# A change to a kernel

A Trainium2 kernel in Tile. Each change is traced through the code before it is run; then its result is given, and at the end why.

## The inputs

From the reference program:

~~~python
D_MODEL = 1024
BATCH = 1
SEQ = 256
DEPTH = 2
CHUNK = 64
HEAD_DIM = 64
N_HEADS_ATTN = 8
N_IDX_HEADS = 4
IDX_DIM = 64
TOPK_MAX = 256
Q_BLOCK = 64
N_HEADS_RET = 4
N_HEADS_MLSTM = 4
CONV_WIDTH = 4
ROPE_THETA = 10000.0
N_EXPERTS = 16
N_GROUPS = 4
EXPERTS_PER_GROUP = N_EXPERTS // N_GROUPS
TOP_K_EXPERTS = 2
D_FF_EXPERT = 256
LN_EPS = 1e-5
MIX_ATTN = N_HEADS_ATTN * HEAD_DIM
MIX_RET = N_HEADS_RET * HEAD_DIM
MIX_MLSTM = N_HEADS_MLSTM * HEAD_DIM
D_MIX = MIX_ATTN + MIX_RET + MIX_MLSTM
DEEPNORM_ALPHA = (2.0 * DEPTH) ** 0.25
DEEPNORM_BETA = (8.0 * DEPTH) ** -0.25
SPLIT_SIZES = (
    MIX_ATTN, MIX_ATTN, MIX_ATTN,
    N_IDX_HEADS * IDX_DIM, IDX_DIM, N_IDX_HEADS,
    MIX_RET, MIX_RET, MIX_RET, MIX_RET,
    MIX_MLSTM, MIX_MLSTM, MIX_MLSTM, MIX_MLSTM,
    N_HEADS_MLSTM, N_HEADS_MLSTM,
)
IN_PROJ_WIDTH = sum(SPLIT_SIZES)
SPLIT_OFFSETS = tuple(int(v) for v in np.cumsum((0,) + SPLIT_SIZES)[:-1])
SPLIT_POINTS = SPLIT_OFFSETS[1:]
~~~

The reference program's inputs, by name, type and shape:

~~~text
x: float32 [1, 256, 1024]
c: float32 [1, 1024]
positions: int32 [1, 256]
w_ada: float32 [2, 1024, 6144]
b_ada: float32 [2, 6144]
w_in: float32 [2, 1024, 3916]
i_bias: float32 [2, 4]
f_bias: float32 [2, 4]
conv_w: float32 [2, 4, 512]
conv_b: float32 [2, 512]
w_out: float32 [2, 1024, 1024]
ln_mix_g: float32 [2, 1024]
ln_mix_b: float32 [2, 1024]
w_router: float32 [1024, 16]
b_router: float32 [16]
w_gate: float32 [2, 16, 1024, 256]
w_up: float32 [2, 16, 1024, 256]
w_down: float32 [2, 16, 256, 1024]
ln_ffn_g: float32 [2, 1024]
ln_ffn_b: float32 [2, 1024]
~~~

## The kernel

This version passes the check below. Parts that the changes do not touch are left out, as marked.

~~~python
import math
from contextlib import ExitStack, nullcontext
import numpy as np
import concourse.bass as bass
import concourse.tile as tile
from concourse import mybir
from concourse.bass import ds
F32 = mybir.dt.float32
F32R = mybir.dt.float32r
BF = mybir.dt.bfloat16
I32 = mybir.dt.int32
U32 = mybir.dt.uint32
AF = mybir.ActivationFunctionType
OP = mybir.AluOpType
AX = mybir.AxisListType
P = 128
T = 256
D = 1024
KD = D // P
L = 2
E = 16
CAP = 64
EPS = 1e-5
ALPHA = (2.0 * L) ** 0.25
NEG = -1e30
HIDDEN = -3.0e38
TAKEN = -3.3e38
BEST = 3.0e38
WIDX = 332
WIN = (WIDX,) + (512,) * 7
AHEAD = 22
AHEAD_SPLIT = 400
NORM_FIRST = 4
DIRECT = 5
SP = ((3,), (3,))
DNS = ((7,), ())
LATE_ROWS = (False, True)
LATER = [{2: [(0, 5)], 6: [(0, 9), (1, 0), (1, 2)], 3: [(0, 6), (0, 7)], 5: [(0, 8)], 7: [(1, 3), (1, 1)], 1: [(0, 4)]}, {2: [(1, 5), (1, 8)], 6: [(1, 10), (1, 7), (1, 6)], 7: [(1, 9)]}]
EARLY = [[], [(1, 4)]]
LAST = [[(0, 10), (0, 11)], [(1, 11)]]
POOLED = [(1, 5), (0, 6), (0, 7)]
SLOT = {"ring": 1024, "X": 2048, "H": 2048, "O": 2048, "S": 2048, "P": 1024,
        "w": 512, "rope": 512, "sg": 512, "e": 512, "a": 512, "h": 256, "g0": 1024, "g1": 1024, "row": 1024}
BUFS = {"ring": 10, "X": 1, "H": 3, "O": 2, "S": 3, "P": 6,
        "w": 8, "rope": 4, "sg": 3, "e": 3, "a": 3, "h": 3, "g0": 1, "g1": 1, "row": 2}
BANKS = {"mm": 4, "s": 2, "t": 2}
PAR = {}
# ... lines 48 to 53 left out
NPAR = _n
W_OUT_ORDER = (6, 7, 4, 5, 0, 1, 2, 3)
class Stream:
    def __init__(self, tc, make, ahead):
        self.tc, self.nc, self.make, self.ahead = tc, tc.nc, make, ahead
        self.src, self.index, self.tiles, self.at, self.stop = [], {}, {}, 0, None
    def add(self, key, ap, parts=4, tag="ring", which=None, behind=False):
        n = ap.shape[-1] // parts
        for i in which or range(parts):
            self.index[key + (i,)] = len(self.src)
            self.src.append((key + (i,), ap[:, i * n:(i + 1) * n], tag, behind))
    def advance(self, n):
        while self.at < min(n, len(self.src)):
            key, ap, tag, behind = self.src[self.at]
            t = self.make(tag)
            w = ap.shape[-1]
            with self.tc.issue_after(self.last.ins) if behind else nullcontext():
                self.last = self.nc.sync.dma_start(t[:, :w], ap)
            self.tiles[key] = t
            self.at += 1
    def tile(self, key, k):
        if k == 0:
            self.two = self.get(key)
        return self.two
    def get(self, key):
        i = self.index[key]
        self.advance(min(i + 1 + self.ahead, self.stop or len(self.src)))
        return self.tiles.pop(key)
def trunk(tc, x_tok, x_chn, par, pos, rows, b_ada, w_ada, w_idx, w_in, w_out, w_gu, w_dn, out):
    with ExitStack() as ctx:
        _trunk(ctx, tc, x_tok, x_chn, par, pos, rows, b_ada, w_ada, w_idx, w_in, w_out, w_gu, w_dn, out)
def _trunk(ctx, tc, x_tok, x_chn, par, pos, rows, b_ada, w_ada, w_idx, w_in, w_out, w_gu, w_dn, out):
    nc = tc.nc
    V, A, G, PE = nc.vector, nc.scalar, nc.gpsimd, nc.tensor
    cst = ctx.enter_context(tc.tile_pool(name="cst", bufs=1))
    wk = ctx.enter_context(tc.tile_pool(name="wk", bufs=1))
    pools = {k: ctx.enter_context(tc.tile_pool(name="sb_" + k, bufs=n)) for k, n in BUFS.items()}
    banks = {k: ctx.enter_context(tc.tile_pool(name="ps_" + k, bufs=n, space=bass.MemoryType.PSUM)) for k, n in BANKS.items()}
    dram = ctx.enter_context(tc.tile_pool(name="dram", bufs=1, space=bass.MemoryType.DRAM))
    table = [dram.tile([DIRECT * P + 1, D], F32, name=f"table{l}") for l in range(L)]
    def ps(tag):
        return banks[tag].tile([P, 512], F32, name="ps_" + tag, tag=tag)
    def sb(tag, dt=F32):
        return pools[tag].tile([P, SLOT[tag]], dt, name="sb_" + tag, tag=tag)
    st = Stream(tc, sb, AHEAD)
    def chunk(l, n):
        return w_idx[l] if n == 0 else w_in[l, n - 1]
    def norm_rows(i):
        for j in range(2):
            st.add(("row", i, j), rows[2 * i + j, None, :].to_broadcast([P, D]), 1, "row", behind=True)
    for l in range(L):
        if l == 0:
            st.add(("ada", l, 0), w_ada[l, 0])
            for i in range(4):
                if i < 3:
                    st.add(("ada", l, i + 1), w_ada[l, i + 1])
                for n in (0, 1):
                    st.add(("in", l, n), chunk(l, n), which=(i,))
        for la, na in EARLY[l]:
            st.add(("ada", la, na), w_ada[la, na])
        if l:
            norm_rows(2 * l - 1)
        for n in range(8):
            if l or n > 1:
                st.add(("in", l, n), chunk(l, n))
            for la, na in LATER[l].get(n, ()):
                st.add(("ada", la, na), w_ada[la, na])
        norm_rows(2 * l)
        for n, which in ((0, (0, 1)), (1, (0, 1)), (0, (2,)), (1, (2,)), (0, (3,)), (1, (3,))):
            st.add(("out", l, n), w_out[l, n], which=which)
        for la, na in LAST[l]:
            st.add(("ada", la, na), w_ada[la, na])
        st.add(("gu", l, 0), w_gu[l, 0], 8, which=range(6))
        st.add(("dn", l, 0), w_dn[l, 0], 4, "P")
        st.add(("gu2", l, 1), w_gu[l, 1], 4, "S", range(2))
        st.add(("gu", l, 1), w_gu[l, 1], 8, which=(4, 5, 6, 7))
        st.add(("dn", l, 1), w_dn[l, 1], 4, "P", (0, 1))
        st.add(("dn", l, 1), w_dn[l, 1], 4, "g0", (2,))
        st.add(("gu4", l, 0), w_gu[l, 0], 16, "w", range(12, 16))
        st.add(("dn4", l, 1), w_dn[l, 1], 8, "w", (6, 7))
        st.add(("gu4", l, 2), w_gu[l, 2], 16, "w", (14, 15))
        st.add(("gu2", l, 2), w_gu[l, 2], 4, "O", (0,))
        st.add(("gu", l, 2), w_gu[l, 2], 8, which=range(2, 7))
        for p in range(3, E // 2 + 1):
            if p == E // 2:
                pass
            elif p in SP[l]:
                st.add(("gu", l, p), w_gu[l, p], 8, which=range(2))
                st.add(("gu2", l, p), w_gu[l, p], 4, "S", (2,))
                st.add(("gu", l, p), w_gu[l, p], 8, which=(2, 3, 6, 7))
            else:
                st.add(("gu", l, p), w_gu[l, p], 8)
            if p - 1 in DNS[l]:
                st.add(("dn", l, p - 1), w_dn[l, p - 1], 4, "P", (0, 1))
                st.add(("dn2", l, p - 1), w_dn[l, p - 1], 2, "S", (1,))
            else:
                st.add(("dn", l, p - 1), w_dn[l, p - 1], 4, "P")
    norm_rows(2 * L - 1)
    posi = cst.tile([P, 2], I32, name="posi")
    A.dma_start(posi, pos)
    pr = cst.tile([P, NPAR], F32, name="pr")
    nc.sync.dma_start(pr, par)
    xT = sb("H")
    st.advance(4)
    for i in range(4):
        nc.sync.dma_start(xT[:, i * 512:(i + 1) * 512], x_chn[:, i * 512:(i + 1) * 512])
        st.advance((8, 10, 12, 14)[i])
    def par_(k):
        return pr[:, PAR[k]]
    def act(o, i, f, bias=0.0, scale=1.0, accum=None):
        if accum is None:
            return A.activation(o, i, f, bias=bias, scale=scale)
        return A.activation(o, i, f, bias=bias, scale=scale, accum_out=accum)
    cact = cst.tile([P, KD], F32, name="cact")
    ce = cst.tile([P, 8], F32, name="ce")
    A.preload_act_table_set("natural_log_exp_and_others")
    act(ce, par_("c"), AF.Exp, scale=-1.0)
    V.tensor_scalar(ce, ce, 1.0, None, op0=OP.add)
    V.reciprocal(ce, ce)
    first = V.tensor_tensor(cact, ce, par_("c"), op=OP.mult)
    rowz = cst.tile([P, 6, 256], F32, name="rowz")
# ... lines 175 to 179 left out
    bada = cst.tile([P, L, 8, 4], F32, name="bada")
    V.tensor_copy(bada, par_("bada").rearrange("p (l n j) -> p l n j", l=L, n=8))
    V.tensor_scalar(bada[:, :, :, 2:4], bada[:, :, :, 2:4], 1.0, None, op0=OP.add)
    ident = cst.tile([P, P], F32, name="ident")
# ... lines 184 to 186 left out
    ones = cst.tile([P, 1], F32, name="ones")
    V.memset(ones, 1.0)
    identb = cst.tile([P, P], BF, name="identb")
    V.tensor_copy(identb, ident)
    onesb = cst.tile([P, P], BF, name="onesb")
    V.memset(onesb, 1.0)
    blk = cst.tile([P, P], F32, name="blk")
# ... lines 194 to 196 left out
    cen = cst.tile([P, P], F32, name="cen")
    V.tensor_sub(cen, ident, blk)
    epsc = cst.tile([P, 1], F32, name="epsc")
    V.memset(epsc, EPS)
    unit = cst.tile([P, 2], F32, name="unit")
# ... lines 202 to 204 left out
    trin = cst.tile([P, P], BF, name="trin")
# ... lines 206 to 209 left out
    below = cst.tile([P, P], BF, name="below")
# ... lines 211 to 213 left out
    vis0 = cst.tile([P, 128], F32, name="vis0")
    V.memset(vis0, 0.0)
    V.memset(vis0[0:64, 64:128], HIDDEN)
    vis1 = cst.tile([P, 256], F32, name="vis1")
# ... lines 218 to 220 left out
    quad = cst.tile([P, 1], F32, name="quad")
    V.tensor_reduce(quad, ident.rearrange("p (g r) -> p g r", g=4)[:, :, 0], axis=AX.X, op=OP.add)
    sel16 = cst.tile([P, E], F32, name="sel16")
    V.tensor_reduce(sel16, ident.rearrange("p (g e) -> p e g", g=4)[:, 0:E, :], axis=AX.X, op=OP.add)
    iota64 = cst.tile([P, CAP], F32, name="iota64")
    G.iota(iota64, pattern=[[1, CAP]], base=1, channel_multiplier=0, allow_small_or_imprecise_dtypes=True)
    row0 = cst.tile([P, 2 * DIRECT], F32, name="row0")
    G.iota(row0, pattern=[[CAP, 2 * DIRECT]], base=0, channel_multiplier=0, allow_small_or_imprecise_dtypes=True)
    pidx = cst.tile([P, 1], F32, name="pidx")
    G.iota(pidx, pattern=[[0, 1]], base=1, channel_multiplier=1, allow_small_or_imprecise_dtypes=True)
    V.tensor_scalar(pidx[64:128, :], pidx[64:128, :], -64.0, None, op0=OP.add)
    hm = cst.tile([P, 4], F32, name="hm")
# ... lines 233 to 237 left out
    ropec = cst.tile([P, 2, 32], F32, name="ropec")
    ropes = cst.tile([P, 2, 32], F32, name="ropes")
    posf = cst.tile([P, 2], F32, name="posf")
    ang = sb("rope")[:, 0:64].rearrange("p (t f) -> p t f", t=2)
    kk = sb("rope")[:, 0:64].rearrange("p (t f) -> p t f", t=2)
    with tc.issue_after(first.ins):
        V.tensor_copy(posf, posi)
    for tt in range(2):
        V.tensor_scalar(ang[:, tt, :], par_("freq"), posf[:, tt:tt + 1], None, op0=OP.mult)
    MAGIC = 12582912.0
    V.tensor_scalar(kk, ang, 1.0 / (2 * math.pi), MAGIC, op0=OP.mult, op1=OP.add)
    V.tensor_scalar(kk, kk, MAGIC, None, op0=OP.subtract)
# ... lines 250 to 254 left out
    PI = 3.1415925
# ... lines 256 to 261 left out
    dec = cst.tile([P, 4, 256], F32, name="dec")
    rel = sb("e")[:, 0:256]
    G.iota(rel, pattern=[[1, 256]], base=0, channel_multiplier=-1, allow_small_or_imprecise_dtypes=True)
    lg8 = cst.tile([P, 1], F32, name="lg8")
# ... lines 266 to 272 left out
    identr = cst.tile([P, P], F32R, name="identr")
    V.tensor_copy(identr, ident)
    rankz = cst.tile([P, 256], BF, name="rankz")
# ... lines 276 to 282 left out
    modc = [cst.tile([P, 4, 8], F32, name=f"modc{l}") for l in range(L)]
    g1 = [[None, None] for _ in range(L)]
    def brow_of(l, n):
        half, kind = divmod(n, 6)
        r, c = divmod(4 * l + 2 * half + kind - 4, 3)
        return 32 * r + 32, brow[:, c, :]
    def ada_half(pa, l, n, i, bias=False):
        w = [st.get(("ada", l, n, i + j)) for j in range(2)]
        for g in range(4):
            k = 2 * i + g
            PE.matmul(pa[32 * g:32 * g + 32, :], cact[:, k:k + 1].to_broadcast([P, 32]), w[g // 2][:, (g % 2) * 512:(g % 2) * 512 + 512],
                      start=(i == 0), stop=(i == 2), tile_position=(0, 32 * g))
        if bias and i == 0:
            r, b = brow_of(l, n)
            PE.matmul(pa[0:32, :], ident[:, r:r + 1].to_broadcast([P, 32]), b, start=False, stop=False, tile_position=(0, 0))
    def ada_sums(l, n, tag, bias=False):
        pa = ps(tag)
        for i in (0, 2):
            ada_half(pa, l, n, i, bias)
        return pa
    def ada(l, n, tag="t"):
        a = sb("a")
        (V.tensor_copy if n < 4 and l == 0 else A.copy)(a, ada_sums(l, n, tag))
        modulation(l, n, a, quad, tag)
    pending = []
    def ada_pool(l, n):
        a = sb("a")
        for i in range(4):
            w = st.get(("ada", l, n, i))
            for j in range(2):
                k = 2 * i + j
                q = w[:, j * 512:(j + 1) * 512]
                o = a if k == 0 else q
                act(o, q, AF.Copy, scale=cact[:, k:k + 1])
                if k:
                    G.tensor_tensor(a, a, q, op=OP.add)
        return a
    def modulation(l, n, a, sel, tag, biased=False, after=None):
        half, kind = divmod(n, 6)
        pb = ps(tag)
        if kind > 3:
            kind -= 4
            if kind == 0:
                g1[l][half] = sb(f"g{half}")
            o = slice(kind * 512, kind * 512 + 512)
            if not biased:
                r, b = brow_of(l, n)
                V.tensor_tensor(a[r:r + 1, :], a[r:r + 1, :], b[r:r + 1, :], op=OP.add)
            with tc.issue_after(after.ins) if after else nullcontext():
                PE.matmul(pb, sel.to_broadcast([P, P]), a, start=True, stop=True)
            if half:
                act(g1[l][half][:, o], pb, AF.Identity, bias=unit[:, 0:1], scale=1.0 / ALPHA)
            else:
                act(g1[l][half][:, o], pb, AF.Identity, bias=ones)
        else:
            if sel is quad:
                for j in range(4):
                    PE.transpose(pb[:, j * P:(j + 1) * P], a[:, j * P:(j + 1) * P], ident)
                m = wk.tile([P, 4], F32, name="mod", tag="mod", bufs=2)
                V.tensor_reduce(m, pb.rearrange("p (j g r) -> p j g r", j=4, g=4)[:, :, :, 0], axis=AX.X, op=OP.add)
            else:
                m = pb[:, 0:4]
                for j in range(4):
                    PE.matmul(pb[:, j:j + 1], a[:, j * P:(j + 1) * P], sel, start=True, stop=True)
            V.tensor_tensor(modc[l][:, 2 * half:2 * half + 2, 2 * kind:2 * kind + 2], m.rearrange("p (s k) -> p s k", s=2),
                            bada[:, l, 4 * half + kind, :].rearrange("p (s k) -> p s k", s=2), op=OP.add)
    def split(hi, lo, src):
        A.copy(hi, src)
        V.tensor_tensor(lo, src, hi.bitcast(F32), op=OP.subtract)
    def wsplit(src, after=None):
        n = src.shape[-1]
        hi, lo = sb("w", F32R)[:, :n], sb("w", F32R)[:, :n]
        if after is not None:
            with tc.issue_after(normeda[min(after, 1)].ins):
                A.copy(hi, src)
            with tc.issue_after(normed.ins if after else lstat.last.ins):
                V.tensor_tensor(lo, src, hi.bitcast(F32), op=OP.subtract)
            return hi, lo
        with tc.high_priority(offset=AHEAD_SPLIT):
            split(hi, lo, src)
        return hi, lo
    def three(o, a, b, start, stop):
        PE.matmul(o, a[0], b[0], start=start, stop=False)
        PE.matmul(o, a[1], b[0], start=False, stop=False)
        return PE.matmul(o, a[0], b[1], start=False, stop=stop)
    def lstat(parts, eps=epsc):
        bs = wk.tile([P, 2, 6], F32, name="bs", tag="bs", bufs=2)
        for i, q in enumerate(parts):
            V.bn_stats(bs[:, i, :], q)
        mv = wk.tile([P, 2], F32, name="mv", tag="mv", bufs=2)
        lstat.last = V.bn_aggr(mv, bs)
        rs = wk.tile([P, 1], F32, name="rs", tag="rs", bufs=2)
        act(rs, mv[:, 1:2], AF.Ln, bias=eps)
        act(rs, rs, AF.Exp, scale=-0.5)
        return mv, rs
    def shift(m, rs):
        mr = wk.tile([P, 1], F32, name="mr", tag="mr", bufs=2)
        G.tensor_scalar(mr, m[:, 0:1], rs, -1.0, op0=OP.mult, op1=OP.mult)
        return mr
    def affine_rows(dst, xn, i, add=False):
        t = [st.get(("row", i, j, 0)) for j in range(2)]
        for c0 in (0, 512):
            for tt in range(2):
                o = slice(tt * D + c0, tt * D + c0 + 512)
                q = (xn if add else dst)[:, o]
                G.tensor_tensor(q, xn[:, o], t[0][:, c0:c0 + 512], op=OP.mult)
                G.tensor_tensor(q, q, t[1][:, c0:c0 + 512], op=OP.add)
                if add:
                    G.tensor_tensor(dst[:, o], dst[:, o], q, op=OP.add)
    def projections(l, hT, inputs=None):
        hv = [t.rearrange("p (k t) -> p k t", k=KD) for t in hT]
        def blocks(n, q=range(4)):
            for i in q:
                w = st.get(("in", l, n, i))
                for k in range(2):
                    yield 2 * i + k, w[:, k * WIN[n]:(k + 1) * WIN[n]]
        def rows_part(k, w, tiles, shared=False):
            for tt in range(2):
                three(tiles[tt], [h[:, k, tt * P:(tt + 1) * P] for h in hv], w, k == 0 and not (shared and tt),
                      k == KD - 1 and not (shared and tt == 0))
        def cols_part(k, w, tiles):
            for j, t in enumerate(tiles):
                three(t, [x[:, j * P:(j + 1) * P] for x in w], [h[:, k, :] for h in hv], k == 0 and j % 2 == 0,
                      k == KD - 1 and j % 2 == 1)
        def rows_proj(n, tiles):
            for k, w in blocks(n):
                rows_part(k, wsplit(w, k if n == 0 and k < NORM_FIRST else None), tiles)
            behind(n)
        def mixed_proj(n, rows, cols):
            for k, w in blocks(n):
                w = wsplit(w)
                rows_part(k, [x[:, 0:256] for x in w], rows, True)
                cols_part(k, [x[:, 256:512] for x in w], cols)
            behind(n)
        def behind(n):
            if l == 0 and n == 5:
                with tc.issue_after(st.last.ins):
                    nc.sync.dma_start(xres, x_tok)
            while pending:
                modulation(*pending.pop(0), ones, "t")
            for la, na in LATER[l].get(n, ()):
                if (la, na) in POOLED:
                    pending.append((la, na, ada_pool(la, na)))
                else:
                    ada(la, na)
# ... lines 428 to 440 left out
        oT = [sb("O", F32R), sb("O", F32R)]
# ... lines 442 to 456 left out
        iwm = wk.tile([P, 2, 12], F32, name="iwm", tag="iwm")
        kq = sb("S")
# ... lines 459 to 473 left out
        for tt in range(2):
            n = P * (tt + 1)
            sc = wk.tile([P, n], F32, name=f"sc{tt}", tag=f"sc{tt}")
            rl = sb("P")[:, :4 * n].rearrange("p (h s) -> p h s", h=4)
# ... lines 478 to 486 left out
            m8 = wk.tile([P, 8], F32, name=f"m8{tt}", tag=f"m8{tt}")
# ... lines 488 to 493 left out
        aqT = sb("S")[:, 0:1024].rearrange("p (j t) -> p j t", j=4)
# ... lines 495 to 507 left out
        pTs = [[sb("P")[:, 0:768].rearrange("p (h t) -> p h t", h=2) for _ in range(2)] for _ in range(2)]
        for tt in range(2):
            n = P * (tt + 1)
            per = 512 // n
            mx = wk.tile([P, 8], F32, name="mx", tag="mx", bufs=2)
            sm = wk.tile([P, 8], F32, name="sm", tag="sm", bufs=2)
# ... lines 514 to 552 left out
        V.tensor_scalar(fx, fx, 0.0, None, op0=OP.min)
        V.tensor_tensor(fx, fx, fa, op=OP.subtract)
        V.tensor_tensor_scan(fs, fx, fx, 0.0, op0=OP.add, op1=OP.bypass)
# ... lines 556 to 558 left out
        V.tensor_tensor_scan(fa, ra, ra, 0.0, op0=OP.max, op1=OP.bypass)
# ... lines 560 to 564 left out
        acol = wk.tile([P, 2, 4], F32, name="acol", tag="acol")
        V.tensor_scalar(acol, pc[:, 0:256].rearrange("p (t h) -> p t h", t=2)[:, :, 0:4], lg8, None, op0=OP.add)
        wT = [sb("P")[:, 0:768].rearrange("p (h t) -> p h t", h=2) for _ in range(2)]
# ... lines 568 to 589 left out
        mq = sb("S")
# ... lines 591 to 594 left out
            def tap(i):
                o = PAR["conv_w"].start + l * 16 + j * 4 + i
                return pr[:, o:o + 1]
# ... lines 598 to 605 left out
        V.tensor_tensor(mqk, sg, cv, op=OP.mult)
        def scores(q, k):
            for j in range(2):
                pq = [ps("s") for _ in range(2)]
                for k0, q0, o in ((0, 0, slice(0, 256)), (128, 128, slice(256, 384))):
                    for s, r in enumerate((slice(0, 64), slice(64, 128))):
                        PE.matmul(pq[s][:, o], k[r, j, k0:k0 + 128], q[r, j, q0:256], start=True, stop=True, tile_position=(64 * s, 0))
                for s in range(2):
                    yield 2 * j + s, pq[s]
# ... lines 615 to 625 left out
        def causal_out(o, lhs, rhs):
            for j in range(2):
                for c0, c1, r0, kt, a, b in ((0, 128, 0, 0, True, True), (128, 256, 128, 0, True, False), (128, 256, 256, 1, False, True)):
                    for s in range(2):
                        PE.matmul(o[s * 64:s * 64 + 64, j * 256 + c0:j * 256 + c1], lhs(kt, 2 * j + s),
                                  rhs[2 * j + s][:, r0:r0 + 128], start=a, stop=b, tile_position=(0, 64 * s))
# ... lines 632 to 637 left out
        V.tensor_tensor(em, den, em, op=OP.max)
        act(em, em, AF.Ln)
        V.tensor_tensor(em, em, lo_, op=OP.add)
        act(em, em, AF.Exp, scale=-1.0)
        V.tensor_tensor(em, pnum, em, op=OP.mult)
        pcn = ps("s")
        PE.matmul(pcn, cen, em, start=True, stop=True)
        def head_rstd(src):
            sq = sb("e")
            act(sq, src, AF.Square)
            pvv = ps("s")
            PE.matmul(pvv, blk, sq, start=True, stop=True)
            act(sq, pvv, AF.Ln, bias=epsc)
            act(sq, sq, AF.Exp, scale=-0.5)
            return sq
        def out_split(o0, nb, src):
            hi, lo = (o[:, o0:o0 + nb, :] for o in ov)
            s3 = src.rearrange("p (k t) -> p k t", k=nb)
            A.copy(hi, s3)
            V.tensor_tensor(lo, s3, hi.bitcast(F32), op=OP.subtract)
        rstd = head_rstd(pcn)
        V.tensor_tensor(rstd, pcn, rstd, op=OP.mult)
# ... lines 660 to 662 left out
        rq = sb("S")
# ... lines 664 to 671 left out
        sdb = sb("S")
# ... lines 673 to 681 left out
        for tt in range(2):
            v3 = pv[tt].rearrange("p (h d) -> p h d", h=4)
            mu = wk.tile([P, 4], F32, name="mu", tag="mu", bufs=2)
# ... lines 685 to 691 left out
        V.tensor_tensor(rg, pgt, rg, op=OP.mult)
        py = ps("s")
        causal_out(py, lambda kt, h: rv[:, kt, h * 64:(h + 1) * 64], sd)
        rstd = head_rstd(py)
        V.tensor_tensor(rstd, py, rstd, op=OP.mult)
        V.tensor_tensor(rstd, rstd, rg, op=OP.mult)
# ... lines 698 to 700 left out
        av = sb("S")[:, 0:1024].rearrange("p (t d) -> p t d", t=2)
# ... lines 702 to 713 left out
    def residual(z, x, p, tt, n):
        o = slice(tt * D + n * 512, tt * D + n * 512 + 512)
        V.scalar_tensor_tensor(z[:, o], x[:, o], ALPHA, p[tt][n], op0=OP.mult, op1=OP.add)
        return z[:, o]
    def make_aff(gcol, bcol, sc, sh, name):
        gp = wk.tile([P, 8], F32, name=name + "g", tag=name + "g")
        bp = wk.tile([P, 8], F32, name=name + "b", tag=name + "b")
        V.tensor_tensor(gp, gcol, sc, op=OP.mult)
        V.tensor_tensor(bp, bcol, sc, op=OP.mult)
        V.tensor_tensor(bp, bp, sh, op=OP.add)
        return gp, bp
    def transposed(xn, tt, k):
        pt = ps("t")
        for j in range(4):
            PE.transpose(pt[:, j * P:(j + 1) * P], xn[:, tt * D + (k + j) * P:tt * D + (k + j + 1) * P], ident)
        return pt
    xn = None
    for l in range(L):
        sh, sc = modc[l][:, 0, :], modc[l][:, 1, :]
        hT = [sb("H", F32R), sb("H", F32R)]
        def inputs(i):
            ada(0, i)
            for k in (2 * i, 2 * i + 1):
                h = sb("h")
                V.tensor_scalar(h, xT[:, k * 256:(k + 1) * 256], sc[:, k:k + 1], sh[:, k:k + 1], op0=OP.mult, op1=OP.add)
                split(hT[0][:, k * 256:(k + 1) * 256], hT[1][:, k * 256:(k + 1) * 256], h)
        if l == 0:
            xres = sb("X")
        else:
            gp, bp = make_aff(par_("lnf_g")[:, (l - 1) * 8:l * 8], par_("lnf_b")[:, (l - 1) * 8:l * 8], sc, sh, "affm")
            for la, na in EARLY[l]:
                with tc.issue_after(tail.ins):
                    sums = ada_sums(la, na, "s", True)
            for k0 in range(0, KD, 2):
# ... lines 748 to 762 left out
            for la, na in EARLY[l]:
                a = sb("a")
                with tc.issue_after(moved.ins):
                    A.copy(a, sums)
                modulation(la, na, a, quad, "t", True)
            xres = sb("X")
            affine_rows(xres, xn, 2 * l - 1)
        oT = projections(l, hT, inputs)
        while pending:
            modulation(*pending.pop(0), ones, "t")
        st.stop = st.index[("gu4", l, 2, 15)] + 1
        ov = [t.rearrange("p (k t) -> p k t", k=KD) for t in oT]
        pd = [[None, None], [None, None]]
        xn = z = sb("H")
        def out_part(tt, n, j, w):
            return three(pd[tt][n], [o[:, W_OUT_ORDER[j], tt * P:(tt + 1) * P] for o in ov], w, j == 0, j == KD - 1)
        def out_w(n, j):
            if j % 2 == 0:
                out_w.w = st.get(("out", l, n, j // 2))
                for i in range(2):
                    q = out_w.w[:, i * 512:(i + 1) * 512]
                    with tc.high_priority(offset=AHEAD_SPLIT):
                        G.tensor_tensor(q, q, g1[l][0][:, n * 512:(n + 1) * 512], op=OP.mult)
            return wsplit(out_w.w[:, (j % 2) * 512:(j % 2) * 512 + 512])
# ... lines 787 to 795 left out
        ws = [(n, j, out_w(n, j)) for n in range(2) for j in (6, 7)]
        st.ahead = AHEAD + 8
        gp, bp = make_aff(par_("lnm_g")[:, l * 8:l * 8 + 8], par_("lnm_b")[:, l * 8:l * 8 + 8], modc[l][:, 3, :], modc[l][:, 2, :], "afff")
        wrg = wk.tile([P, KD, E], F32, name="wrg", tag="wrg")
# ... lines 800 to 804 left out
        h2 = sb("O")
        h2v = h2.rearrange("p (t k x) -> p t k x", t=2, k=KD)
        last = None
        for tt in range(2):
            for n, j, w in ws:
                if last is None:
                    last = out_part(tt, n, j, w)
                else:
                    with tc.issue_after(last.ins):
                        last = out_part(tt, n, j, w)
        with tc.issue_after(last.ins):
            pa = [ps("mm") for _ in LAST[l]]
            for (la, na), q in zip(LAST[l], pa):
                ada_half(q, la, na, 0, True)
        for tt in range(2):
# ... lines 820 to 822 left out
            for k0 in (0, 4):
# ... lines 824 to 826 left out
                for k in range(k0, k0 + 4):
                    last = PE.matmul(pl[:, tt * E:(tt + 1) * E], h2v[:, tt, k, :], wrg[:, k, :], start=False, stop=(tt == 1 and k == KD - 1))
        with tc.issue_after(last.ins):
            for (la, na), q in zip(LAST[l], pa):
                ada_half(q, la, na, 2, True)
        sg = wk.tile([P, 2, E], F32, name="sig", tag="sig")
# ... lines 833 to 837 left out
        V.tensor_scalar(sg, sg, 1.0, None, op0=OP.add)
        V.reciprocal(sg, sg)
        bi = wk.tile([P, 2, E], F32, name="bi", tag="bi")
        V.tensor_tensor(bi, sg, par_("br")[:, None, :].to_broadcast([P, 2, E]), op=OP.add)
        b4 = bi.rearrange("p t (g x) -> p (t g) x", x=4)
        s6 = wk.tile([P, 8, 6], F32, name="s6", tag="s6")
# ... lines 844 to 847 left out
        gs = wk.tile([P, 2, 8], F32, name="gs", tag="gs")
        V.memset(gs, HIDDEN)
        V.tensor_reduce(gs[:, :, 0:4], s6.rearrange("p (t g) x -> p t g x", t=2), axis=AX.X, op=OP.max)
        top = wk.tile([P, 2, 8], F32, name="top", tag="top")
        V.memset(top, 3.0e38)
        cand = wk.tile([P, 2, E], F32, name="cand", tag="cand")
        sel = wk.tile([P, 2, E], F32, name="sel", tag="sel")
# ... lines 855 to 865 left out
        selb = wk.tile([P, 2, E], BF, name="selb", tag="selb")
        V.tensor_scalar(selb, cand, TAKEN, None, op0=OP.is_equal)
        V.tensor_scalar(sel, cand, TAKEN, None, op0=OP.is_equal)
        gate = wk.tile([P, 2, E], F32, name="gate", tag="gate")
        gsum = wk.tile([P, 2], F32, name="gsum", tag="gsum")
# ... lines 871 to 876 left out
        rank = wk.tile([P, 2, E], F32, name="rank", tag="rank")
        V.scalar_tensor_tensor(rank, pk[:, 0:2 * E].rearrange("p (t e) -> p t e", t=2), 1.0, sel, op0=OP.add, op1=OP.mult)
        most = wk.tile([P, 1], F32, name="most", tag="most")
        mosti = wk.tile([P, 1], I32, name="mosti", tag="mosti")
        V.tensor_reduce(most, pk[:, 2 * E:3 * E], axis=AX.X, op=OP.max)
        V.tensor_copy(mosti, most)
        oh = sb("O", F32R)
        ohv = oh.rearrange("p (t e s) -> p t e s", t=2, e=E)
        def one_hot(qs):
            for tt in range(2):
                for q in qs:
                    last = V.tensor_tensor(ohv[:, tt, 4 * q:4 * q + 4, :], iota64[:, None, :].to_broadcast([P, 4, CAP]),
                                    rank[:, tt, 4 * q:4 * q + 4, None].to_broadcast([P, 4, CAP]), op=OP.is_equal)
            return last
        one_hot((0,))
        V.tensor_tensor(gate, sg, sel, op=OP.mult)
        V.tensor_reduce(gsum, gate, axis=AX.X, op=OP.add)
        V.reciprocal(gsum, gsum)
        V.tensor_tensor(gate, gate, gsum[:, :, None].to_broadcast([P, 2, E]), op=OP.mult)
        count = nc.values_load(mosti[0:1, 0:1], min_val=0, max_val=T)
        xrow = sb("X")
        G.memset(xrow, 0.0)
        def overflow():
            fg = wk.tile([P, 2, E], F32, name="fg", tag="fg")
            V.tensor_scalar(fg, rank, float(CAP), None, op0=OP.is_gt)
            V.tensor_tensor(fg, fg, gate, op=OP.mult)
            fa = [[sb("a"), sb("a")], [sb("a"), sb("e")]]
            wt = [sb("rope") for _ in range(4)]
            for k in range(KD):
                V.tensor_scalar(h2v[:, :, k, :], h2v[:, :, k, :], gp[:, k:k + 1], bp[:, k:k + 1], op0=OP.mult, op1=OP.add)
            for tt in range(2):
                for n in range(2):
                    V.memset(fa[tt][n], 0.0)
            with tc.For_i(0, E // 2, 1) as ip:
                for s in range(2):
                    pt = [ps("mm") for _ in range(2)]
                    for kh in range(2):
                        for k in range(4):
                            nc.sync.dma_start(wt[k], w_gu[l, ds(ip, 1), :, kh * 4096:(kh + 1) * 4096].rearrange("a p (q s k n) -> s q k (a p) n", q=2, s=2, k=2)[s, k // 2, k % 2])
                        for tt in range(2):
                            for k in range(4):
                                PE.matmul(pt[tt], h2v[:, tt, 4 * kh + k, :], wt[k],
                                          start=(kh == 0 and k == 0), stop=(kh == 1 and k == 3))
                    for k in range(4):
                        nc.sync.dma_start(wt[k], w_dn[l, ds(ip, 1)].rearrange("a p (n s k c) -> s n k (a p) c", n=2, s=2, k=2)[s, k // 2, k % 2])
                    for tt in range(2):
                        si = sb("h")
                        act(si, pt[tt][:, 0:256], AF.Exp, scale=-1.0)
                        act(si, si, AF.Ln, bias=ones)
                        act(si, si, AF.Exp, scale=-1.0)
                        V.scalar_tensor_tensor(si, pt[tt][:, 0:256], fg[:, tt, s:s + 1], si, op0=OP.mult, op1=OP.mult)
                        V.tensor_tensor(si, pt[tt][:, 256:512], si, op=OP.mult)
                        ph = ps("t")
                        for j in range(2):
                            PE.transpose(ph[:, j * P:(j + 1) * P], si[:, j * P:(j + 1) * P], ident)
                        hd = sb("h")
                        A.copy(hd, ph[:, 0:256])
                        for n in range(2):
                            po = ps("t")
                            for k in range(2):
                                PE.matmul(po, hd[:, k * P:(k + 1) * P], wt[2 * n + k],
                                          start=(k == 0), stop=(k == 1))
                            V.tensor_tensor(fa[tt][n], po, fa[tt][n], op=OP.add)
                nx = sb("e")[:, 0:2 * E].rearrange("p (t e) -> p t e", t=2)
                V.tensor_copy(nx, fg)
                V.tensor_copy(fg[:, :, 0:E - 2], nx[:, :, 2:E])
            for tt in range(2):
                for n in range(2):
                    o = slice(tt * D + n * 512, tt * D + (n + 1) * 512)
                    V.tensor_tensor(fa[tt][n], fa[tt][n], g1[l][1][:, n * 512:(n + 1) * 512], op=OP.mult)
                    V.tensor_tensor(xrow[:, o], fa[tt][n], xrow[:, o], op=OP.add)
        def gather(xg, q, k0, tag="mm"):
            pt = ps(tag)
            for j in range(2):
                k = k0 + j
                for tt in range(2):
                    for i, src in enumerate((xh, xl)):
                        last = PE.matmul(pt[:, j * 256:(j + 1) * 256], src[:, tt * D + k * P:tt * D + (k + 1) * P],
                                  oh[:, tt * D + q * 256:tt * D + (q + 1) * 256], start=(tt + i == 0), stop=(tt + i == 2))
            for j in range(2):
# ... lines 957 to 960 left out
                else:
                    V.tensor_scalar(o, t, gp[:, k:k + 1], bp[:, k:k + 1], op0=OP.mult, op1=OP.add)
            return last
        xg = sb("S")
        gl = gather(xg, 0, 0, "t")
        for (la, na), q in zip(LAST[l], pa):
            with tc.issue_after(ae.ins):
                a = sb("a")
                A.copy(a, q)
            modulation(la, na, a, quad, "mm", True, gl if na == 11 else None)
        with tc.If(count > CAP):
            overflow()
        st.stop, st.ahead = None, AHEAD
        hot = one_hot((1, 2, 3))
        prk = ps("t")
        for tt in range(2):
            PE.transpose(prk[0:E, tt * P:(tt + 1) * P], rank[:, tt, :], ident)
        V.tensor_copy(rankz[0:E, :], prk[0:E, 0:256])
        gx = wk.tile([P, 2, 8, 4], F32R, name="gx", tag="gx")
        g3 = gate.rearrange("p t (x s) -> p t x s", s=2)
        V.tensor_copy(gx[:, :, :, 0:2], g3)
        V.tensor_tensor(gx[:, :, :, 2:4], g3, gx[:, :, :, 0:2].bitcast(F32), op=OP.subtract)
        at = wk.tile([P, 2, 2 * DIRECT], F32, name="at", tag="at")
        has = wk.tile([P, 2, 2 * DIRECT], F32, name="has", tag="has")
        two = wk.tile([P, 2, 8], F32, name="two", tag="two")
        which = wk.tile([P, 2, 2], U32, name="which", tag="which")
        with tc.issue_after(hot.ins):
            V.tensor_tensor(at, rank[:, :, 0:2 * DIRECT], row0[:, None, :].to_broadcast([P, 2, 2 * DIRECT]), op=OP.add)
            V.scalar_tensor_tensor(has, rank[:, :, 0:2 * DIRECT], float(CAP), sel[:, :, 0:2 * DIRECT], op0=OP.is_le, op1=OP.mult)
            V.tensor_tensor(at, at, has, op=OP.mult)
            for tt in range(2):
                V.max(out=two[:, tt, :], in_=at[:, tt, :])
            V.tensor_copy(which, two[:, :, 0:2])
        def table_rows():
            for i in range(2):
                r = sb("H")
                for tt in range(2):
                    o = slice(tt * D, (tt + 1) * D)
                    G.indirect_dma_start(out=r[:, o], out_offset=None, in_=table[l],
                                         in_offset=bass.IndirectOffsetOnAxis(ap=which[:, tt, i:i + 1], axis=0),
                                         bounds_check=DIRECT * P, oob_is_err=False)
                    for c0 in (0, 512):
                        o = slice(tt * D + c0, tt * D + c0 + 512)
                        V.tensor_tensor(xrow[:, o], xrow[:, o], r[:, o], op=OP.add)
        def slot_gates():
            pgs = ps("t")
            for p in range(E // 2):
                for tt in range(2):
                    PE.matmul(pgs[:, 4 * p:4 * p + 4], oh[:, tt * D + p * P:tt * D + (p + 1) * P], gx[:, tt, p, :], start=(tt == 0), stop=(tt == 1))
            sgt = wk.tile([P, 8, 4], F32, name="sgt", tag="sgt")
            sgate = wk.tile([P, 8], F32, name="sgate", tag="sgate")
            V.tensor_tensor(sgt, pgs[:, 0:32].rearrange("p (x c) -> p x c", c=4), hm[:, None, :].to_broadcast([P, 8, 4]), op=OP.mult)
            V.tensor_reduce(sgate, sgt, axis=AX.X, op=OP.add)
            return sgate
        def parts_of(key):
            fine = (key[0] + "4",) + key[1:3]
            if fine + (2 * key[3],) in st.index:
                return [st.get(fine + (2 * key[3] + k,)) for k in range(2)]
            w = st.get(key)
            return [w[:, k * 512:(k + 1) * 512] for k in range(2)]
        def gate_up(p):
            pgu = ps("s")
            order = (2, 3, 0, 1) if p == 1 else range(4)
            for i in order:
                if ("gu2", l, p, i) in st.index:
                    w = st.get(("gu2", l, p, i))
                    ws = [w[:, 0:1024], w[:, 1024:2048]]
                    ws = [[w[:, k * 512:(k + 1) * 512] for k in range(2)] for w in ws]
                else:
                    ws = [parts_of(("gu", l, p, 2 * i + s)) for s in range(2)]
                for k in range(2):
                    for s in range(2):
                        c0 = (2 * i + k) * 256 + p % 2 * P + s * 64
                        PE.matmul(pgu[s * 64:s * 64 + 64, :], xg[:, c0:c0 + 64], ws[s][k],
                                  start=(i == order[0] and k == 0), stop=(i == order[3] and k == 1), tile_position=(0, 64 * s))
            return pgu
        def activation(p, pgu):
            si = sb("rope")[:, 0:256]
            act(si, pgu[:, 0:256], AF.Exp, scale=-1.0)
            act(si, si, AF.Ln, bias=ones)
            act(si, si, AF.Exp, scale=-1.0)
            V.scalar_tensor_tensor(si, pgu[:, 0:256], sgate[:, p:p + 1], si, op0=OP.mult, op1=OP.mult)
            V.tensor_tensor(si, pgu[:, 256:512], si, op=OP.mult)
            return si
        def slot_rows(p, pt):
            for s in range(2):
                PE.matmul(pt[s * 64:s * 64 + 64, 256:512], identb[:, 2 * p + s:2 * p + s + 1].to_broadcast([P, 64]), rankz,
                          start=True, stop=True, tile_position=(0, 64 * s))
            ohT = sb("e", F32R)[:, 0:256]
            V.tensor_scalar(ohT, pt[:, 256:512], pidx, None, op0=OP.is_equal)
            return ohT
# ... lines 1052 to 1054 left out
        for step in range(E // 2 + 1):
            if step < E // 2:
                pgu = gate_up(step)
                if step == 0:
                    sgate = slot_gates()
                now.append((pgu, activation(step, pgu)))
            if step == 0:
                continue
            p = step - 1
            pgu, si = now.pop(0)
            pt = pgu if LATE_ROWS[l] else ps("t")
            for j in range(2):
                PE.transpose(pt[:, j * P:(j + 1) * P], si[:, j * P:(j + 1) * P], ident)
            hdT = sb("sg")[:, 0:256].rearrange("p (j t) -> p j t", j=2)
            A.copy(hdT, pt[:, 0:256].rearrange("p (j t) -> p j t", j=2))
            if p % 2 == 0 and p < E // 2 - 2:
                xg = sb("S")
                for i in range(4):
                    gather(xg, p // 2 + 1, 2 * i)
            if p == 1:
                with tc.issue_after(stored.ins):
                    affine_rows(xrow, xn, 2 * l, True)
            if p == DIRECT:
                py = [[ps("mm") for _ in range(2)] for _ in range(2)]
                table_rows()
            if p >= DIRECT:
                ohT = slot_rows(p, pt)
            for n in range(2):
                if ("dn2", l, p, n) in st.index:
                    wd = st.get(("dn2", l, p, n))
                    wd = [wd[:, 0:1024], wd[:, 1024:2048]]
                    wd = [[w[:, k * 512:(k + 1) * 512] for k in range(2)] for w in wd]
                else:
                    wd = [parts_of(("dn", l, p, 2 * n + s)) for s in range(2)]
                pyb = ps("t")
                for k in range(2):
                    for s in range(2):
                        PE.matmul(pyb[s * 64:s * 64 + 64, :], hdT[:, k, s * 64:s * 64 + 64], wd[s][k],
                                  start=(k == 0), stop=(k == 1), tile_position=(0, 64 * s))
                yg = sb("e")
                if p < DIRECT:
                    V.tensor_tensor(yg, pyb, g1[l][1][:, n * 512:(n + 1) * 512], op=OP.mult)
                    stored = G.dma_start(table[l][1 + p * P:1 + (p + 1) * P, n * 512:(n + 1) * 512], yg)
                    continue
                if p == E // 2 - 1 and n == 1:
                    parts = (yg,)
                else:
                    parts = sb("w", F32R), sb("w", F32R)
                with tc.high_priority(offset=AHEAD_SPLIT):
                    V.tensor_tensor(yg, pyb, g1[l][1][:, n * 512:(n + 1) * 512], op=OP.mult)
                    if len(parts) == 2:
                        split(*parts, yg)
                if p == E // 2 - 1:
                    for tt in range(2):
                        o = slice(tt * D + n * 512, tt * D + n * 512 + 512)
                        hi, lo = sb("w", F32R), sb("w", F32R)
                        split(hi, lo, xrow[:, o])
                        PE.matmul(py[tt][n], identr, hi, start=False, stop=False)
                        PE.matmul(py[tt][n], identr, lo, start=False, stop=False)
                for tt in range(2):
                    for m, y in enumerate(parts):
                        o = ohT[:, tt * P:(tt + 1) * P]
                        tail = PE.matmul(py[tt][n], o if len(parts) == 2 else o.bitcast(F32), y, start=(p == DIRECT and m == 0), stop=(p == E // 2 - 1 and m == len(parts) - 1))
        xn = z = sb("H")
        if l < L - 1:
            normeda = [None, None]
            for tt in range(2):
# ... lines 1122 to 1125 left out
                normeda = normeda[1:] + [act(xn[:, o], py[tt][1], AF.Identity, scale=rs, bias=shift(m, rs))]
    ends = [st.get(("row", 2 * L - 1, j, 0)) for j in range(2)]
    for tt in range(2):
        m, rs = lstat(py[tt], unit[:, 1:2])
# ... lines 1130 to 1142 left out
def layout(x, c, positions, w_ada, b_ada, w_in, i_bias, f_bias, conv_w, conv_b, w_out, ln_mix_g, ln_mix_b,
# ... lines 1144 to 1149 left out
    def cols(v, n):
        return v.reshape(-1, n, P).transpose(2, 0, 1).reshape(P, -1)
# ... lines 1152 to 1165 left out
    r["rows"] = np.stack(rows)
    turn = np.concatenate([h * 3072 + np.concatenate([s * D + i * 256 + np.arange(256) for i in range(4) for s in range(2)]
                                                     + [2 * D + np.arange(D)]) for h in range(2)])
    ba = a["b_ada"][:, turn].reshape(L, 2, 6, 512)
    r["b_ada"] = ba[:, :, 4:].reshape(4 * L, 512)
    pr[:, PAR["bada"]] = ba[:, :, :4].reshape(L * 32, P).T
    r["w_ada"] = a["w_ada"][:, :, turn].reshape(L, KD, P, 12, 512).transpose(0, 3, 2, 1, 4).reshape(L, 12, P, 4096)
    r["par"] = pr
    wi = a["w_in"].reshape(L, KD, P, -1).transpose(0, 2, 1, 3)
# ... lines 1175 to 1180 left out
    r["w_out"] = a["w_out"].reshape(L, KD, P, 2, 512)[:, list(W_OUT_ORDER)].transpose(0, 3, 2, 1, 4).reshape(L, 2, P, 4096)
    gu = np.concatenate([a["w_gate"], a["w_up"]], -1)
    r["w_gu"] = gu.reshape(L, E // 2, 2, 4, 2, P, 512).transpose(0, 1, 5, 3, 2, 4, 6).reshape(L, E // 2, P, 8192)
    r["w_dn"] = a["w_down"].reshape(L, E // 2, 2, 2, P, 2, 512).transpose(0, 1, 4, 5, 2, 3, 6).reshape(L, E // 2, P, 4096)
    return {k: np.ascontiguousarray(v) for k, v in r.items()}
def kernel(**inputs):
    import concourse.bacc as _bacc
    from concourse.bass_utils import run_bass_kernel_spmd as _run
    nc = _bacc.Bacc("TRN2", target_bir_lowering=False, num_devices=1, dynamic_dma_scratch_size=1024)
    arrays = layout(**inputs)
    args = {k: nc.dram_tensor(k, v.shape, mybir.dt.from_np(v.dtype), kind="ExternalInput").ap() for k, v in arrays.items()}
    args["out"] = nc.dram_tensor("out", (P, 2 * D), F32, kind="ExternalOutput").ap()
    with tile.TileContext(nc, schedule_with_timeline_sim=True) as tc:
        trunk(tc, **args)
    r = _run(nc, [arrays], core_ids=[0])
    return np.ascontiguousarray(r.results[0]["out"].reshape(P, 2, D).transpose(1, 0, 2).reshape(1, T, D))
~~~

## The check

Each version is built for the chip and then run in the instruction-level simulator with its race detector on. The run must end, and the outputs must be finite and agree with the reference within bounds. A version can fail by a data race, a semaphore race, a deadlock, NaN or inf, wrong values, a read of memory that it has not written, or a refusal by the build. The simulator fills memory that was never written with NaN and refuses most reads of bytes that still belong to an earlier tile. Tile gives a tile its slot at its first write; tiles of one tag take their slots in the order in which the code first writes them, while other ready work may be reordered; a deadlock over slots is found when the kernel is built.

## Change 1, to the kernel above

~~~diff
--- before.py
+++ after.py
@@ -1,5 +1,6 @@
 import math
 from contextlib import ExitStack, nullcontext
+from itertools import cycle
 import numpy as np
 import concourse.bass as bass
 import concourse.tile as tile
@@ -32,8 +33,6 @@
 AHEAD_SPLIT = 400
 NORM_FIRST = 4
 DIRECT = 5
-SP = ((3,), (3,))
-DNS = ((7,), ())
 LATE_ROWS = (False, True)
 LATER = [{2: [(0, 5)], 6: [(0, 9), (1, 0), (1, 2)], 3: [(0, 6), (0, 7)], 5: [(0, 8)], 7: [(1, 3), (1, 1)], 1: [(0, 4)]}, {2: [(1, 5), (1, 8)], 6: [(1, 10), (1, 7), (1, 6)], 7: [(1, 9)]}]
 EARLY = [[], [(1, 4)]]
@@ -124,30 +123,26 @@
         for la, na in LAST[l]:
             st.add(("ada", la, na), w_ada[la, na])
         st.add(("gu", l, 0), w_gu[l, 0], 8, which=range(6))
-        st.add(("dn", l, 0), w_dn[l, 0], 4, "P")
         st.add(("gu2", l, 1), w_gu[l, 1], 4, "S", range(2))
         st.add(("gu", l, 1), w_gu[l, 1], 8, which=(4, 5, 6, 7))
-        st.add(("dn", l, 1), w_dn[l, 1], 4, "P", (0, 1))
-        st.add(("dn", l, 1), w_dn[l, 1], 4, "g0", (2,))
+        st.add(("dn", l, 0), w_dn[l, 0], 4, "P")
+        st.add(("gu", l, 2), w_gu[l, 2], 8, "P", (0, 1))
+        st.add(("gu", l, 2), w_gu[l, 2], 8, "g0", (2,))
         st.add(("gu4", l, 0), w_gu[l, 0], 16, "w", range(12, 16))
-        st.add(("dn4", l, 1), w_dn[l, 1], 8, "w", (6, 7))
-        st.add(("gu4", l, 2), w_gu[l, 2], 16, "w", (14, 15))
-        st.add(("gu2", l, 2), w_gu[l, 2], 4, "O", (0,))
-        st.add(("gu", l, 2), w_gu[l, 2], 8, which=range(2, 7))
-        for p in range(3, E // 2 + 1):
-            if p == E // 2:
-                pass
-            elif p in SP[l]:
-                st.add(("gu", l, p), w_gu[l, p], 8, which=range(2))
-                st.add(("gu2", l, p), w_gu[l, p], 4, "S", (2,))
-                st.add(("gu", l, p), w_gu[l, p], 8, which=(2, 3, 6, 7))
-            else:
-                st.add(("gu", l, p), w_gu[l, p], 8)
-            if p - 1 in DNS[l]:
-                st.add(("dn", l, p - 1), w_dn[l, p - 1], 4, "P", (0, 1))
-                st.add(("dn2", l, p - 1), w_dn[l, p - 1], 2, "S", (1,))
-            else:
-                st.add(("dn", l, p - 1), w_dn[l, p - 1], 4, "P")
+        st.add(("gu4", l, 2), w_gu[l, 2], 16, "w", range(6, 10))
+        st.add(("gu2", l, 2), w_gu[l, 2], 4, "O", (3,))
+        turn = cycle(["ring"] * BUFS["ring"] + ["P"] * BUFS["P"])
+        st.add(("gu", l, 2), w_gu[l, 2], 8, next(turn), (5,))
+        for p in range(1, E // 2):
+            for i in range(4):
+                st.add(("dn", l, p), w_dn[l, p], 4, next(turn), (i,))
+            if p + 2 < E // 2:
+                for i in range(8):
+                    if p + 2 == 3 and i in (4, 5):
+                        if i == 4:
+                            st.add(("gu2", l, 3), w_gu[l, 3], 4, "S", (2,))
+                    else:
+                        st.add(("gu", l, p + 2), w_gu[l, p + 2], 8, next(turn), (i,))
     norm_rows(2 * L - 1)
     posi = cst.tile([P, 2], I32, name="posi")
     A.dma_start(posi, pos)
@@ -770,7 +765,7 @@
         oT = projections(l, hT, inputs)
         while pending:
             modulation(*pending.pop(0), ones, "t")
-        st.stop = st.index[("gu4", l, 2, 15)] + 1
+        st.stop = st.index[("gu4", l, 2, 9)] + 1
         ov = [t.rearrange("p (k t) -> p k t", k=KD) for t in oT]
         pd = [[None, None], [None, None]]
         xn = z = sb("H")
@@ -970,7 +965,7 @@
             modulation(la, na, a, quad, "mm", True, gl if na == 11 else None)
         with tc.If(count > CAP):
             overflow()
-        st.stop, st.ahead = None, AHEAD
+        st.stop, st.ahead = None, AHEAD + 4
         hot = one_hot((1, 2, 3))
         prk = ps("t")
         for tt in range(2):
@@ -1001,7 +996,8 @@
                                          bounds_check=DIRECT * P, oob_is_err=False)
                     for c0 in (0, 512):
                         o = slice(tt * D + c0, tt * D + c0 + 512)
-                        V.tensor_tensor(xrow[:, o], xrow[:, o], r[:, o], op=OP.add)
+                        last = V.tensor_tensor(xrow[:, o], xrow[:, o], r[:, o], op=OP.add)
+            return last
         def slot_gates():
             pgs = ps("t")
             for p in range(E // 2):
@@ -1039,7 +1035,8 @@
             act(si, pgu[:, 0:256], AF.Exp, scale=-1.0)
             act(si, si, AF.Ln, bias=ones)
             act(si, si, AF.Exp, scale=-1.0)
-            V.scalar_tensor_tensor(si, pgu[:, 0:256], sgate[:, p:p + 1], si, op0=OP.mult, op1=OP.mult)
+            with tc.issue_after(added.ins) if p == E // 2 - 1 else nullcontext():
+                V.scalar_tensor_tensor(si, pgu[:, 0:256], sgate[:, p:p + 1], si, op0=OP.mult, op1=OP.mult)
             V.tensor_tensor(si, pgu[:, 256:512], si, op=OP.mult)
             return si
         def slot_rows(p, pt):
@@ -1076,16 +1073,11 @@
                     affine_rows(xrow, xn, 2 * l, True)
             if p == DIRECT:
                 py = [[ps("mm") for _ in range(2)] for _ in range(2)]
-                table_rows()
+                added = table_rows()
             if p >= DIRECT:
                 ohT = slot_rows(p, pt)
             for n in range(2):
-                if ("dn2", l, p, n) in st.index:
-                    wd = st.get(("dn2", l, p, n))
-                    wd = [wd[:, 0:1024], wd[:, 1024:2048]]
-                    wd = [[w[:, k * 512:(k + 1) * 512] for k in range(2)] for w in wd]
-                else:
-                    wd = [parts_of(("dn", l, p, 2 * n + s)) for s in range(2)]
+                wd = [parts_of(("dn", l, p, 2 * n + s)) for s in range(2)]
                 pyb = ps("t")
                 for k in range(2):
                     for s in range(2):
~~~

### Trace

1. The diff, hunk by hunk.
 - Import: adds `cycle`; `SP` and `DNS` are removed.
 - Stream list: `dn(0)` moves behind `gu2(1)` and `gu(1)`. `gu(2)` pieces 0, 1 go to tag "P", piece 2 to "g0", pieces 3, 4 as `gu4` 6..9 to "w", pieces 6, 7 as `gu2` 3 to "O", piece 5 to "ring". `dn(1)`.. and `gu(3)`.. alternate over ten "ring" and six "P" tiles, with `gu2(3,2)` in "S".
 - `st.stop` is now taken from `("gu4", l, 2, 9)`.
 - After the `tc.If`, `st.ahead` becomes `AHEAD + 4` = 26 instead of 22.
 - `table_rows` returns `last`, kept as `added`; the last activation's first Vector op is issued behind it.
 - The `dn2` branch is removed.

2. Are all keys still present? `gate_up(2)` asks for gu 0, 1 (P), 2 (g0), 3 through `gu4` 6, 7, 4 through `gu4` 8, 9, 5 (ring), and `gu2` 3 for i=3. `gate_up(3)` takes `gu2` 2 for pieces 4, 5 and the rest singly. gu 4..7 come from p = 2..5; dn 1..7 from the loop, dn 0 apart. With no `dn4` in the index, `parts_of` falls to `st.get(key)`, width 1024. `st.tile` has no caller in the printed lines. Every lookup has a producer, and widths 512, 1024 and 2048 fit w, ring/P/g0 and O/S.

3. `added` is set at p = DIRECT = 5, in step 6; `activation(7, …)` runs in step 7 and reads it there. `issue_after` ties a Vector op to an earlier Vector op. The adds need the gathers, which need `stored` rows from p<5 only, and nothing of step 7. No cycle arises.

4. Positions in one layer's stream, with gu(0) piece 0 as position 0: gu0 0..5, S 6, 7, gu1 8..11, dn0 12..15, P 16, 17, g0 18, w 19..26, O 27, gu2_5 28, dn1 29..32, gu3 33..39 (its S tile at 37), dn2 40..43, gu4 from 44. The old list also had g0 at 18 and w at 19..26, so `st.stop` = 27 in both.

5. Do the mixed ring and P tiles block the sync queue in the expert loop? Consumption is gu0, gu1, dn0, gu2, dn1, gu3, dn2, …, the stream's own order except for the w pieces of gu0. Position 28 needs the ring slot of gu0_0; the first P tile of the cycle, gu3_7 at 39, needs dn0_0's slot. For S, the order is S6, S7, xg0, 37, xg1: position 37 waits for `gate_up(1)`, whose inputs all lie before it, and xg1 takes the other slot freed there. The gu0 w pieces at 19..22 come before 28. No cycle in the first, middle or last trips.

6. `st.ahead` next. In layer 0 the value is 22 until the out projection, then 30, then 26 after the If. The next printed assignment is `st.ahead = AHEAD + 8` in layer 1, which stands after `ws = [...]`. So layer 1's projections and all of its printed `out_w` calls run with 26. Formerly they ran with 22.

7. Layer 1 before position 0: LAST[1] has one entry, so ada is at -4..-1; out is at -12..-5 in the order (0,0) (0,1) (1,0) (1,1) (0,2) (1,2) (0,3) (1,3); rows at -14, -13; ada(1,9) at -18..-15.

8. First consequence: the last get of ada(1,9), at -15, advances to below 12, so S6 and S7 are traced during `behind(7)`. Could that starve `av`? S has 3 slots. If chunk 7 feeds `av`, then `av` takes the third slot and xg0 follows it, with no cycle. The lines placing chunk 7 are left out, so this stays open.

9. Second consequence, `out_w`. `out_w(1, 6)` calls `st.get(("out", 1, 1, 3))`, at -5: `advance(min(-5 + 1 + 26, 27))` = 22, so positions up to 21 are traced. That includes g0 at 18 and w at 19, 20, 21. `out_w(0, 6)`, at -6, already reaches 20. With 22 the bound was -5 + 23 = 18, so it ended at 17, before g0 and every w tile. In layer 0 LAST has eight tiles, the last out is at -9, and the bound is 14.

10. Is the g0 tile at 18 itself a block? Its DMA waits for the last read of `g1[1][0]`, by the multiply in `out_w(1, 6)`. That needs only out tiles at or before -5, ahead of it on the sync queue. No cycle comes from this one.

11. The "w" tag has 8 slots. `ws` holds four results of `wsplit`, for n = 0, 1 and j = 6, 7: four pairs hi/lo, 8 tiles. The consuming loop is `for tt in range(2): for n, j, w in ws`, each `out_part` behind `last`. Pair (0,6) is read again at tt=1, after tt=0 has read pair (1,7). So none of the eight is released before all eight have been written: 8 slots live together.

12. Order of first writes on the tag: w19, w20 and w21 are traced inside `st.get` no later than `out_w(1, 6)`, before the `wsplit` of (1,6) and (1,7). The tag's order is code order, so the stream tiles must receive slots before those four tiles. `high_priority` on the splits does not change the tag's order.

13. When are w19..w21 released? They are `gu4(0)` 12, 13, 14, read only by `gate_up(0)` through `parts_of`. That needs `xg`, hence the router, hence the statistics after the out projection, hence pair (1,7). Eight pair tiles plus three stream tiles need 11 slots of 8. Pair (1,7) waits for w19..w21 or for pair (0,6); w19 waits on `gate_up(0)`; pair (0,6) waits on tt=1. That is a closed cycle.

14. Could left-out lines 787–795 alter this? They match the passing version, and the get of (1,3) stands in the printed `out_w(1, 6)`. An unseen assignment of `st.ahead` or `st.stop` there would change the bound.

15. Weighing: keys, widths, `added` and the expert loop hold. The larger look-ahead carried from layer 0 into layer 1 places three long-lived w tiles ahead of splits that need all eight slots. That happens on every schedule and would be met while the kernel is built, as a slot deadlock.

Verdict before the run: it deadlocks (chance of passing: 5 in 100).

### Result

The version deadlocked.

~~~text
DeadlockException: Deadlock detected!
Tile sb_X_5650 (needed by I-5651, InstMemset from kernel.py::893) is waiting for a slot of tag 'X' of pool 'sb_X' (bufs=1); all of that tag's slots are held by sb_X_3694.
Tile sb_P_5945 (needed by I-5946, InstDMACopy from kernel.py::70) is waiting for a slot of tag 'P' of pool 'sb_P' (bufs=6); all of that tag's slots are held by sb_P_5283, sb_P_5285, sb_P_5287, sb_P_5311, sb_P_5337, sb_P_5361.
Tile sb_ring_5154 (needed by I-5155, InstDMACopy from kernel.py::70) is waiting for a slot of tag 'ring' of pool 'sb_ring' (bufs=10); all of that tag's slots are held by sb_ring_5028, sb_ring_5042, sb_ring_5044, sb_ring_5050, sb_ring_5052, sb_ring_5069, sb_ring_5071, sb_ring_5077, sb_ring_5079, sb_ring_5132.
Tile sb_w_5450 (needed by I-5452, InstTensorTensor from kernel.py::346) is waiting for a slot of tag 'w' of pool 'sb_w' (bufs=8); all of that tag's slots are held by sb_w_5409, sb_w_5433, sb_w_5437, sb_w_5438, sb_w_5441, sb_w_5442, sb_w_5445, sb_w_5449.
If the tiles on a line above must be live at the same time, raise bufs= for their tag or give some of them another tag.
  line 1185, in kernel: with tile.TileContext(nc, schedule_with_timeline_sim=True) as tc:
~~~

## Trying a fix

Steps 6, 9 and 11–13 name this fault. On tag 'w', sb_w_5409, 5433 and 5445 are w19 to w21; 5437, 5438, 5441 and 5442 are pairs (0,6) and (0,7). Pair (1,6) holds 5449 and lacks sb_w_5450. Layer 1 must regain look-ahead 22 before its projections.

~~~diff
--- before.py
+++ after.py
@@ -763,4 +763,5 @@
             xres = sb("X")
             affine_rows(xres, xn, 2 * l - 1)
+        st.ahead = AHEAD
         oT = projections(l, hT, inputs)
         while pending:
~~~

The get at -5 now stops at position 17, so all eight split tiles precede w19 to w26, and S6 and S7 are not drawn forward. The expert loops keep 26. Tiles already traced by the end of layer 0 are ring and row tiles, consumed in order. No pool grows. The remaining risk is a second fault in the mixed ring and P order or behind `added`, hidden until now; recounting both finds no cycle, so passing is likely. Chance of passing: 85 in 100.

The patched version passed the check.

The run confirms that the value carried into layer 1 was the fault and that the expert loops build with 26; it was not on a chip. The patch cures the fault for the check and gives up the longer look-ahead in layer 1's projections. "must regain look-ahead 22 before its projections" is too strict: by the same count 23 also stops before w19, and the line could follow the projections; neither variant was run. S6 and S7 are still traced before the out projection, at -16 and -15.

## Why change 1 failed

The deciding rule comes from the stated check: tiles of one tag are first written in code order. A long-lived stream tile placed before the splits therefore keeps its slot while they wait, and `wsplit` leaves the "w" tag no slot to spare. Before the change, `AHEAD` after the `tc.If` kept layer 1's last "out" get short of any "w" tile; the "w" tiles followed only at later gets, behind all eight pair tiles.

On a chip. The build stops while the instructions are being ordered, so no program exists and nothing reaches a chip.

The trace in hindsight. Two steps contain a slip, and neither touches the verdict. Step 8 lets S6 and S7 be traced through 26 during `behind(7)`. With 26 they are traced earlier, at the gets of -20 and -19; with 22 the bounds at -16 and -15 are 7 and 8, which still cover them. Step 5 says that consumption follows the stream's order except for the w pieces of gu0, but `gate_up(1)` reads positions 8 to 11 before 6 and 7, and `gate_up(2)` reads 28 before 27.

Steps 6, 9, 11 and 13 decided it. The build stopped at the lo of (1,6), one pair earlier than step 13's closing sentence stresses, with the same cycle. Step 14's doubt about unseen lines is settled, since the spacing of the ids fits the bounds 20, 21 and 22. Step 8's open question rested on left-out lines; no "S" line appears in the message, and the patched version traces S6 and S7 before the out projection too. The stream list, judged sound in steps 2, 4 and 5, stands unchanged in the patched version.

To carry over. When a change raises a prefetch distance that persists across a layer loop, recompute the furthest tile reached at each later `get` until the next assignment, and count those tiles by tag beside the code that fills all of that tag's slots.
